# A change to a kernel

A Trainium2 kernel in raw Bass. Each change is traced through the code before it is run; then its result is given, and at the end why.

## The inputs

From the reference program:

~~~python
D_MODEL = 1024
BATCH = 1
SEQ = 256
DEPTH = 2
N_EVEN = (DEPTH + 1) // 2
N_ODD = DEPTH // 2
SB_HEADS = 8
SB_HEAD_DIM = 64
SB_WIDTH = SB_HEADS * SB_HEAD_DIM
Q_BLOCK = 128
CONV_WIDTH = D_MODEL // 2
CONV_KERNEL = 31
EVEN_IN = 3 * SB_WIDTH + 2 * CONV_WIDTH
EVEN_MIX = SB_WIDTH + CONV_WIDTH
POOL_WINDOWS = (2, 4, 8, 16)
POOL_GROUP = D_MODEL // len(POOL_WINDOWS)
N_EXPERTS = 64
TOP_K = 8
N_GROUPS = 8
TOPK_GROUPS = 4
EXPERT_FF = 256
SHARED_FF = 256
ROUTED_SCALE = 2.5
MOE_BLOCK = 256
EPS = 1e-6
kernel_name = "hybrid_sb_conformer_pool_moe_adaln"
_drawn_inputs = setup_inputs
def setup_inputs(seed: int = 0) -> dict:
    key = jax.random.key(seed)
    ks = jax.random.split(key, 26)
    f32 = jnp.float32
    D = D_MODEL
    nrm = lambda k, shape, fan: jax.random.normal(k, shape, f32) * (fan ** -0.5)
    rnd = lambda k, shape, s: s * jax.random.normal(k, shape, f32)
    return {
        "x": jax.random.normal(ks[0], (BATCH, SEQ, D), f32),
        "c": jax.random.normal(ks[1], (BATCH, D), f32),
        "ada_w": rnd(ks[2], (DEPTH, D, 6 * D), 0.01),
        "ada_b": rnd(ks[3], (DEPTH, 6 * D), 0.02),
        "norm1_g": 1.0 + rnd(ks[4], (DEPTH, D), 0.05),
        "norm2_g": 1.0 + rnd(ks[5], (DEPTH, D), 0.05),
        "ev_w_in": nrm(ks[6], (N_EVEN, D, EVEN_IN), D),
        "ev_dw_w": nrm(ks[7], (N_EVEN, CONV_KERNEL, 1, CONV_WIDTH), CONV_KERNEL),
        "ev_dw_b": rnd(ks[8], (N_EVEN, CONV_WIDTH), 0.02),
        "ev_ln_g": 1.0 + rnd(ks[9], (N_EVEN, CONV_WIDTH), 0.05),
        "ev_ln_b": rnd(ks[10], (N_EVEN, CONV_WIDTH), 0.02),
        "ev_w_out": nrm(ks[11], (N_EVEN, EVEN_MIX, D), EVEN_MIX),
        "od_w_in": nrm(ks[12], (N_ODD, D, D), D),
        "od_w_grp": nrm(ks[13], (N_ODD, len(POOL_WINDOWS), POOL_GROUP, POOL_GROUP), POOL_GROUP),
        "od_scale": 1.0 + rnd(ks[14], (N_ODD, D), 0.1),
        "od_w_out": nrm(ks[15], (N_ODD, D, D), D),
        "moe_w_router": nrm(ks[16], (DEPTH, D, N_EXPERTS), D),
        "moe_bias": rnd(ks[17], (DEPTH, N_EXPERTS), 0.01),
        "moe_w1": nrm(ks[18], (DEPTH, N_EXPERTS, D, EXPERT_FF), D),
        "moe_w3": nrm(ks[19], (DEPTH, N_EXPERTS, D, EXPERT_FF), D),
        "moe_w2": nrm(ks[20], (DEPTH, N_EXPERTS, EXPERT_FF, D), EXPERT_FF),
        "sh_w1": nrm(ks[21], (DEPTH, D, SHARED_FF), D),
        "sh_w3": nrm(ks[22], (DEPTH, D, SHARED_FF), D),
        "sh_w2": nrm(ks[23], (DEPTH, SHARED_FF, D), SHARED_FF),
        "final_g": 1.0 + rnd(ks[24], (D,), 0.05),
    }
def setup_inputs(seed=0):
    import zlib
    import numpy as np
    out = dict(_drawn_inputs(seed))
    spreads = {}
    factors = {'norm1_g': 2.785, 'ev_dw_b': 5.718, 'ev_ln_g': 4.267, 'ev_ln_b': 19.397}
    for name, (base, spread) in spreads.items():
        noise = np.random.default_rng([zlib.crc32(name.encode()), seed]).standard_normal(out[name].shape)
        drawn = base * np.exp(spread * noise) if base else spread * noise
        out[name] = __import__('jax').numpy.asarray(drawn.astype(out[name].dtype))
    for name, factor in factors.items():
        out[name] = (out[name] * factor).astype(out[name].dtype)
    return out
~~~

## The kernel

This version passes the check below. Parts that the changes do not touch are left out, as marked.

~~~python
from contextlib import ExitStack
import concourse.bass as bass
from concourse import mybir
F32 = mybir.dt.float32
F32R = mybir.dt.float32r
I32 = mybir.dt.int32
ALU = mybir.AluOpType
ACT = mybir.ActivationFunctionType
AX_X = mybir.AxisListType.X
P = 128
D = 1024
T = 256
TC = T // P
KD = D // P
HEADS, DH = 8, 64
# ... lines 16 to 21 left out
PADP = 16
E = 64
# ... lines 24 to 27 left out
EPS = 1e-6
BIG = 1e30
BLK = 64
MORE = 32
RUN = 4
NMORE = T // MORE
FIXED = 4
WIDE = 8
NARROW = 24
CELLS = 5
def group_columns():
    wide = list(range(FIXED, FIXED + WIDE))
# ... lines 40 to 53 stand in the diff
UNIT = 2048
NSLOT = 12
ROW = 512
SIDE = 3
HB = 256
MTW = P + 2 * RUN
LIST = 64
TRIPS = LIST // RUN
# ... lines 62 to 67 stand in the diff
    def step(self, ins):
        ins.then_inc(self.sem, 1)
        self.n += 1
        return self.n
    def wait(self, upto=None):
        self.eng.wait_ge(self.sem, self.n if upto is None else upto)
def trunk(nc, x_d, vec_d, ada_w, ada_b, ev_w_in, ev_w_out, od_w_in, od_w_grp, od_w_out,
          w_router, moe_bias, w1, w3, w2, s1, s3, s2, final_g, out_d):
    with ExitStack() as ctx:
        def sb(name, shape, dt=F32, where=ctx):
            return where.enter_context(nc.sbuf_tensor(name, shape, dt))
        def sem(name):
            return ctx.enter_context(nc.semaphore(name))
        PS = ctx.enter_context(nc.psum_tensor("PS", [P, 8, 512], F32))
# ... lines 82 to 88 left out
        rows = sb("rows", [P, ROW])
# ... lines 90 to 101 left out
        before = sb("before", [P, P])
# ... lines 103 to 127 left out
        up = sb("up", [P, KD, PADP + T], where=mixer)
# ... lines 129 to 136 left out
        xg = [xn[:].rearrange("p b (k s) -> p (b k) s", s=GW), xg1[:]]
# ... lines 138 to 141 left out
        hot = sb("hot", [P, 2, TC, GW], F32R)
        idw = sb("idw", [P, 2, TC, MTW], F32R)
        hotT = sb("hotT", [P, TC, MTW], F32R)
# ... lines 145 to 162 left out
        wsp = sb("wsp", [P, TC, 2, E + 1], F32R)
# ... lines 164 to 183 left out
        place = sb("place", [P, T])
# ... lines 185 to 270 left out
        class Flow:
            def __init__(self, tag, layer):
                self.base, self.layer = 0, layer
                self.hot_ready = sem(f"{tag}_hot_ready")
# ... lines 275 to 289 left out
        run_up_free = [[sem(f"run{l}_up_free{j}") for j in range(RUN)] for l in range(2)]
        run_down_free = [[sem(f"run{l}_down_free{j}") for j in range(RUN)] for l in range(2)]
        run_up_landed = [sem(f"run{l}_up_landed") for l in range(2)]
        run_down_landed = [sem(f"run{l}_down_landed") for l in range(2)]
        EXPERTS = [(g, j) for g in range(NG) for j in range(len(COLUMNS[g]))]
        FIRST = [EXPERTS.index((g, 0)) for g in range(NG)]
        RUN_CELL = [(len(EXPERTS) - 1 + j) % CELLS for j in range(RUN)]
        OWNER = [max(n for n in range(1, len(EXPERTS)) if (n - 1) % CELLS == cell) for cell in RUN_CELL]
# ... lines 298 to 300 left out
        PARAM_BANK = {(0, 0): 7, (1, 0): 4, (0, 1): 4, (1, 1): 7}
# ... lines 302 to 308 left out
        even_units = (list(zip(ada(0, 0) + sect(0, "gate", "val"), range(12)))
                      + list(zip(sect(0, "k", "q", "v"), range(6)))
                      + [(unit, turning[n % 9]) for n, unit in enumerate(ada(0, 1) + ada(1, 0))]
                      + list(zip(ada(0, 2, range(6)), (10, 11, 0, 1, 2, 3)))
                      + [(("out", 0, i), 6 + i) for i in range(4)]
                      + list(zip(ada(0, 2, range(6, KD)), (12, 13)))
                      + list(zip(ada(1, 1), (4, 5, 14, 10, 11, 0, 1, 2)))
                      + [(("shared", 0, i), NSLOT + i) for i in range(2)])
        odd_units = (list(zip(ada(1, 2, range(4)), (12, 13, 14, 0)))
                     + list(zip(sect(1, "low", "high"), (1, 3, 6, 7))) + [(("grp", 1, 0), 9)]
                     + list(zip([("out", 1, i) for i in range(4)], (4, 2, 5, 10)))
                     + list(zip(ada(1, 2, range(4, KD)), (6, 7, 8, 11)))
# ... lines 321 to 336 left out
        def placed(units):
            rows = []
            for unit, s in units:
                uses[s] += 1
                rows.append((unit, s, occupant[s]))
                at[unit] = (s, 16 * uses[s])
                occupant[s] = last_use(unit)
            return rows
        def ring_place(n, kind):
            return 3 * ((n - 1) % CELLS) + kind
        def given_back(l, n, kind):
            return (main[l].up_filled if kind < 2 else main[l].down_filled), EXPERTS[n][0] + 1
        expert_uses = []
        for l, units in enumerate((even_units, odd_units)):
            schedule.append(placed(units))
            expert_uses.append(list(uses))
            schedule[l].append(list(occupant))
            for n in range(1, len(EXPERTS)):
# ... lines 355 to 358 left out
            for cell in RUN_CELL:
                for i in range(3):
                    occupant[3 * cell + i] = "run up" if i < 2 else "run down"
# ... lines 362 to 377 left out
        def slot_view(s, rows):
            return ring[:, s, :].rearrange("p (k n) -> p k n", k=rows)
# ... lines 380 to 390 left out
        def _(sp):
            sp.dma_start(x[:], x_d.rearrange("(c p) d -> p c d", p=P)).then_inc(x_landed, 16)
            last_trips = []
            def wait_occupant(who):
                if who == "run up":
                    sp.wait_ge(main[0].up_filled, last_trips[0] + NG)
                elif who == "run down":
                    sp.wait_ge(main[0].down_filled, last_trips[0] + NG)
                elif who is not None:
                    sp.wait_ge(*who)
            def load_expert(l, s, i, e, landing):
                sp.dma_start(ring[:, s, :],
                             (w1, w3, w2)[i][l, bass.ds(e, 1)].rearrange("o (p k) n -> p (o k n)", p=P)
                             ).then_inc(landing, 16)
            def place_free(n, kind):
                return 2 * EXPERTS[n - CELLS][0] + (kind == 2) if n > CELLS else -1
# ... lines 407 to 415 left out
            def load_fixed(l, order, prev):
                for n, kind in order:
# ... lines 418 to 422 left out
            def load_groups(l, gs, prev):
                who, tiles = {}, []
                for g in gs:
                    for j, c in enumerate(COLUMNS[g]):
# ... lines 427 to 440 left out
            def load(rows):
                for unit, s, who in rows:
# ... lines 443 to 451 left out
            for l in range(2):
# ... lines 453 to 461 left out
                for g in range(4, NG):
# ... lines 463 to 468 left out
                last_trips.append(trips)
                with sp.Fori(0, trips) as i:
                    who = []
                    for j in range(RUN):
                        c = sp.value_load(ctl[0:1, bass.ds(i * RUN + (TAB_C + j), 1)], min_val=0, max_val=E)
                        who.append(sp.value_load(ctl[0:1, bass.ds(c + TAB_O, 1)], min_val=0, max_val=E - 1))
                    for j in range(RUN):
# ... lines 476 to 478 left out
                    for j in range(RUN):
                        sp.wait_ge(run_down_free[l][j], i + 1)
# ... lines 481 to 483 left out
        def _(pool):
# ... lines 485 to 517 left out
            const(nc.gpsimd.iota(blkno[:], pattern=[[MORE, NMORE]], base=0, channel_multiplier=0,
# ... lines 519 to 521 left out
            for first, lower_cap, cap in reversed(BLOCK_STEPS):
                put(caps[:], ALU.is_ge, -first, [[0, NMORE]], 1, float(MORE * lower_cap))
                put(steps[:], ALU.not_equal, 1 - first, [[0, 1]], 1, float(cap - lower_cap))
            const(nc.gpsimd.iota(number[:], pattern=[[0, 1]], base=0, channel_multiplier=1,
                                allow_small_or_imprecise_dtypes=True))
            const(nc.gpsimd.iota(bias_row[:, 0:FIXED], pattern=[[-AHEAD, FIXED]], base=6 * AHEAD, channel_multiplier=0,
                                allow_small_or_imprecise_dtypes=True))
            nc.gpsimd.iota(bias_row[:, FIXED:E], pattern=[[-1, E - FIXED]], base=-FIXED, channel_multiplier=0,
                           allow_small_or_imprecise_dtypes=True).then_inc(sort_consts, 1)
            pool.wait_ge(att_taken, 4)
            nc.gpsimd.iota(place[:], pattern=[[1, T]], base=0, channel_multiplier=0,
                           allow_small_or_imprecise_dtypes=True).then_inc(place_ready, 1)
            pool.wait_ge(x_added, 2 * TC)
            nc.gpsimd.memset(up[:, :, 0:PADP], 0.0)
# ... lines 536 to 538 left out
        def _(act):
# ... lines 540 to 542 left out
            nc.scalar.activation(condr[:], vec[:, V_C:V_C + KD].unsqueeze(2).to_broadcast([P, KD, 32]), ACT.Silu
# ... lines 544 to 633 left out
                nc.scalar.activation(mixT[:, 4 + m, :], sig[:, m, :], ACT.Silu, scale=vec[:, V_LG + m:V_LG + m + 1],
                                     bias=vec[:, V_LB + m:V_LB + m + 1]).then_inc(conv_mix, 1)
            attended(0)
            exponentials(1)
            copy_gate(0, 0)
            attended(1)
            def gather_out(f, filled, gp, part, bank=7):
                act.wait_ge(f.gather_filled, filled)
                for k in range(2 * part, 2 * part + 2):
                    ins = nc.scalar.activation(xg[gp][:, k, :], PS[:, bank, (k % 2) * GW:(k % 2 + 1) * GW],
                                               ACT.Identity, scale=scl[:, 1, k:k + 1], bias=shf[:, 1, k:k + 1])
                ins.then_inc(f.gather_taken, 1)
            def run_gather_out(f, i, j):
                act.wait_ge(f.gather_filled, i * 2 + (2 * NG + 1 + j))
                for k in range(4 * j, 4 * j + 4):
                    ins = nc.scalar.activation(xg[0][:, k, 0:P], PS[:, 7, (k % 4) * P:(k % 4 + 1) * P],
                                               ACT.Identity, scale=scl[:, 1, k:k + 1], bias=shf[:, 1, k:k + 1])
                ins.then_inc(f.gather_taken, 1)
            def silu(f, pr):
                act.wait_ge(f.up_filled, pr + (f.base + 1))
                nc.scalar.activation(hid[:], PS[:, 6, 0:FF], ACT.Silu).then_inc(f.silu_ready, 1)
            def turn_out(f, pr, width):
                act.wait_ge(f.turn_filled, pr + (f.base + 1))
                nc.scalar.copy(hotT[:, :, 0:width], PS[:, 4, :].rearrange("p (c n) -> p c n", c=TC)[:, :, 0:width]
                               ).then_inc(f.turn_taken, 1)
            def y_high(f, pr):
                act.wait_ge(f.down_filled, pr + (f.base + 1))
                act.wait_ge(f.slotw_ready, pr + (f.base + 1))
                nc.scalar.activation(yh.rearrange("p (b n) -> p b n", b=2), PS[:, 4:6, :], ACT.Copy,
                                     scale=wslot[:, 0:1]).then_inc(f.y_high, 1)
            def moe(l):
# ... lines 665 to 675 left out
                act.wait_ge(shared_used, 2 * l + 1)
                nc.scalar.activation(shs, PS[:, 5, :], ACT.Silu).then_inc(shared_silu, 1)
                f = main[l]
                for part in range(2):
                    gather_out(f, part + 1, 0, part, 7 - part)
                act.wait_ge(turned_filled, l + 1)
                nc.scalar.copy(whereT[0:E, :], PS[0:E, 0, 0:T])
                nc.scalar.copy(wtsT[0:E, :], PS[0:E, 0, T:2 * T]).then_inc(turned_taken, 1)
                for part in range(2, 4):
                    gather_out(f, part + 1, 0, part, 9 - part)
                def group(g):
                    gp, first = 1 - g % 4 // 2, 2 * (g % 2)
                    silu(f, g)
                    if g < NG - 2:
                        gather_out(f, g * 2 + 5, gp, first)
                    if g == NG - 1:
                        run_gather_out(f, 0, 0)
                    if g in (1, 2):
                        act.wait_ge(gate_filled, 3 * l + 1 + g)
                        nc.scalar.copy(gates[:, 1, (g - 1) * 512:g * 512], PS[:, 5, :]).then_inc(gate_ready, 1)
                    turn_out(f, g, P + 2 * len(COLUMNS[g]))
                    if g < NG - 2:
                        gather_out(f, g * 2 + 6, gp, first + 1)
                    y_high(f, g)
                for g in range(NG):
                    group(g)
                act.wait_ge(ctl_ready, l + 1)
                trips = act.value_load(ctl[0:1, 0:1], min_val=1, max_val=TRIPS - 2)
                with act.Fori(0, trips) as i:
                    run_gather_out(f, i, 1)
                    silu(f, i + NG)
                    turn_out(f, i + NG, MTW)
                    y_high(f, i + NG)
                    run_gather_out(f, i + 1, 0)
            moe(0)
            square_sums(2)
            modulate(2, range(4))
            for i in range(KD):
# ... lines 714 to 716 left out
                nc.scalar.copy(up[:, i, PADP:], piece_bank(NEVEN + i)).then_inc(proj_taken, 1)
# ... lines 718 to 730 left out
        def _(dve):
            own = Chain(dve, dve_step)
            V = nc.vector
            def scale_x(n, cs=range(TC)):
                for c in cs:
# ... lines 736 to 741 left out
                    else:
                        for h in range(2):
                            cols = slice(h * 512, (h + 1) * 512)
                            V.scalar_tensor_tensor(out=x[:, c, cols], in0=x[:, c, cols], scalar=stat[:, c:c + 1],
                                                   in1=gates[:, 0, cols], op0=ALU.mult, op1=ALU.mult
# ... lines 747 to 764 left out
            def take_row(l, g):
# ... lines 766 to 773 left out
                else:
                    ins = V.tensor_copy(rows[:], row)
                ins.then_inc(row_taken, 1)
            def params(l, which):
                dve.wait_ge(cols_filled, PARAM_ORDER.index((l, which)) + 1)
                cols = PS[:, PARAM_BANK[l, which], :].rearrange("p (i r) -> p r i", i=4)
# ... lines 780 to 782 left out
                own.step(V.tensor_tensor(halves(shf[:, which, :]), cols[:, 0:64:32], halves(vec[:, bias:bias + KD]),
                                         ALU.add))
                own.step(V.tensor_tensor(halves(scl[:, which, :]), cols[:, 64:128:32],
# ... lines 786 to 800 left out
            def route(l):
# ... lines 802 to 809 left out
                for par in range(2):
                    for c in range(TC):
                        own.step(V.tensor_copy(idw[:, par, c, 0:P], ident[:]))
                own.step(V.memset(ctl[0:1, TAB_O + E:TAB_O + E + 1], 0))
                own.step(V.memset(where[:, :, E:E + 1], -1.0))
                own.step(V.memset(wsp[:, :, :, E:E + 1].bitcast(F32), 0.0))
# ... lines 816 to 825 left out
                for c in range(TC):
                    cs = slice(c * GROUPS, (c + 1) * GROUPS)
                    other = gsc[:, cs].unsqueeze(1).to_broadcast([P, GROUPS, GROUPS])
                    self_ = gsc[:, cs].unsqueeze(2).to_broadcast([P, GROUPS, GROUPS])
# ... lines 830 to 844 left out
                own.step(V.tensor_tensor(bz_g, bz_g, grank[:].unsqueeze(2).to_broadcast(by_group), ALU.mult))
                own.wait()
                own.step(V.tensor_tensor(bz_g, bz_g, goff[:].unsqueeze(2).to_broadcast(by_group), ALU.add))
# ... lines 848 to 889 left out
            def count_blocks(l):
# ... lines 891 to 893 left out
                own.step(V.tensor_copy(wsp[:, :, 0, 0:E], PS[:, 2, 0:TC * E].rearrange("p (c e) -> p c e", c=TC)))
                own.wait()
                own.step(V.tensor_tensor(wsp[:, :, 1, 0:E], PS[:, 2, 0:TC * E].rearrange("p (c e) -> p c e", c=TC),
                                         wsp[:, :, 0, 0:E].bitcast(F32), ALU.subtract))
# ... lines 898 to 907 left out
            def block_list(l):
                dve.wait_ge(list_filled, l + 1)
                own.step(V.tensor_copy(ctl[0:1, TAB_C:TAB_C + LIST], PS[0:1, 3, 8:8 + LIST]))
                own.step(V.scalar_tensor_tensor(out=over[0:1, :], in0=PS[0:1, 3, 8 + LIST:8 + 2 * LIST], scalar=-1.0,
                                                in1=slotno[0:1, :], op0=ALU.mult, op1=ALU.add))
                own.step(V.tensor_scalar(ctlf[0:1, 1:1 + TRIPS], PS[0:1, 3, 8:8 + LIST:RUN], E - 0.5, None,
                                         ALU.is_lt))
                own.wait()
                own.step(V.tensor_scalar(ctl[0:1, TAB_B:TAB_B + LIST], over[0:1, :], float(FIRST_BLOCK), NMORE - 1.0,
                                         ALU.add, ALU.min))
                own.step(V.tensor_reduce(ctlf[0:1, 0:1], ctlf[0:1, 1:1 + TRIPS], AX_X, ALU.add))
# ... lines 919 to 938 stand in the diff
                         dve.value_load(ctl[0:1, bass.ds(i * RUN + (TAB_B + j), 1)], min_val=0, max_val=NMORE - 1))
                        for j in range(RUN)]
            def one_hot_run(f, entries):
                for j, (col, b) in enumerate(entries):
                    for c in range(TC):
                        V.tensor_scalar(hot[:, 0, c, j * MORE:(j + 1) * MORE], place[:, bass.ds(b * MORE, MORE)],
                                        where[:, c, bass.ds(col, 1)], None, ALU.is_equal)
                    for c in range(TC):
# ... lines 947 to 958 stand in the diff
                V.tensor_tensor(hid[:], PS[:, 6, FF:2 * FF], hid[:], ALU.mult
                                ).then_inc(f.hidden_ready, 1)
                dve.wait_ge(f.hidT_filled, pr + (f.base + 1))
                V.tensor_copy(hidT[:], PS[:, 6, 0:2 * P].rearrange("p (m s) -> p m s", m=2)).then_inc(f.hidT_taken, 1)
            def y_low(f, pr):
                dve.wait_ge(f.y_high, pr + (f.base + 1))
                V.scalar_tensor_tensor(out=yl.rearrange("p (b n) -> p b n", b=2), in0=PS[:, 4:6, :],
                                       scalar=wslot[:, 0:1], in1=yh.bitcast(F32).rearrange("p (b n) -> p b n", b=2),
                                       op0=ALU.mult, op1=ALU.subtract).then_inc(f.y_split, 1)
            def moe(l):
                f = main[l]
# ... lines 970 to 979 left out
                for g in range(2):
                    one_hot(g, unsorted).then_inc(f.hot_ready, 1)
# ... lines 982 to 986 left out
                dve.wait_ge(shared_filled, l + 1)
                for m in range(2):
                    V.tensor_tensor(shid[m], PS[:, 4, m * T:(m + 1) * T], shs[:, m * T:(m + 1) * T], ALU.mult
                                    ).then_inc(shared_hidden, 1)
                if l == 0:
                    dve.wait_ge(place_ready, 1)
                for g in range(2):
                    slot_weight_columns(g)
                dve.wait_ge(shared_hidden, 2 * l + 2)
                for g in range(2, 4):
                    one_hot(g).then_inc(f.hot_ready, 1)
# ... lines 998 to 1004 stand in the diff
                        ins = slot_weight_columns(g + 2)
                        if g < NG - 4:
                            ins = one_hot(g + 4)
                        ins.then_inc(f.hot_ready, 1)
                    elif g == NG - 2:
                        one_hot_run(f, run_entries(0))
                    y_low(f, g)
                for g in range(NG):
                    group(g)
                    if g == 0:
                        block_list(l)
                trips = dve.value_load(ctl[0:1, 0:1], min_val=1, max_val=TRIPS - 2)
# ... lines 1017 to 1023 stand in the diff
                dve.wait_ge(f.gather_taken, trips * 2 + (2 * NG + 1))
                residual(l, 1, lambda c: dve.wait_ge(half_scattered, l + 1) if c == 0
                         else dve.wait_ge(f.scattered, trips + NG))
            scale_x(0)
            take_row(0, 0)
            params(0, 0)
            modulate(0, range(4, KD))
            def conv_input(m):
                dve.wait_ge(proj_taken, m + 1)
                val = PIECES.index(("val", m))
                dve.wait_ge(proj_filled, val + 1)
# ... lines 1035 to 1052 left out
            def log_gates(b):
# ... lines 1054 to 1057 left out
                V.tensor_tensor(lg[:, b], lg[:, b], negmask[:].unsqueeze(1).to_broadcast([P, 4, 384]), ALU.mult
# ... lines 1059 to 1065 left out
            def probabilities(b):
                dve.wait_ge(exp_ready, b + 1)
                V.scalar_tensor_tensor(out=zs[:, b], in0=zs[:, b], scalar=1.0,
                                       in1=mask[:].unsqueeze(1).to_broadcast([P, 4, 384]),
# ... lines 1070 to 1085 left out
            V.tensor_tensor(sig, cv, PS[:, 7, 0:T].unsqueeze(1).to_broadcast([P, MC, T]), ALU.subtract
# ... lines 1087 to 1092 left out
            V.tensor_tensor(sig, sig, PS[:, 7, 0:HB].unsqueeze(1).to_broadcast([P, MC, T]), ALU.mult
# ... lines 1094 to 1106 left out
            for m in range(KD):
                g = m // 2
                dve.wait_ge(proj_taken, NACT_EVEN + m + 1)
                src, step = up[:, m, :], 1
# ... lines 1111 to 1116 left out
                own.step(V.scalar_tensor_tensor(out=pooled[:, m, :], in0=src[:, PADP:], scalar=1.0 / w,
                                                in1=up[:, m, PADP:], op0=ALU.mult, op1=ALU.subtract))
                own.step(V.tensor_tensor(fix[:, 0:w], src[:, PADP:PADP + w], icnt[:, 0:w], ALU.mult))
                own.wait()
                V.tensor_tensor(pooled[:, m, 0:w], fix[:, 0:w], up[:, m, PADP:PADP + w], ALU.subtract
# ... lines 1122 to 1127 left out
        def _(pe):
# ... lines 1129 to 1139 left out
            def ada_units(l, g, ks=range(KD)):
                for k in ks:
                    s = landed_wait(("ada", l, (g, k)))
                    for j in range(4):
                        if g == 1:
                            cols = ring[:, s, j * ROW:(j + 1) * ROW]
                        else:
                            cols = (ring[:, s, j // 2 * D:(j // 2 + 1) * D].rearrange("p (q k) -> p q k", k=KD)
                                    [:, :, j % 2 * 4:j % 2 * 4 + 4])
                        ins = M(PS[32 * j:32 * j + 32, ADA_BANK[l, g], :], condr[:, k, :], cols,
                                start=(k == 0), stop=(k == KD - 1))
                    ins.then_inc(ada_used, 1)
            def param_columns(l, which):
                pe.wait_ge(row_taken, ADA_ORDER.index((l, 2 * which, 0)) // KD + 1)
                for i in range(4):
                    ins = nc.tensor.transpose(PS[:, PARAM_BANK[l, which], i * P:(i + 1) * P], rows[:, i::4], ident[:])
# ... lines 1156 to 1171 left out
            def piece(i, parts, sub, n, kind="col"):
# ... lines 1173 to 1181 left out
            def even_piece(i):
                name, m = PIECES[i]
                piece(i, [("in", 0, (name, hk)) for hk in range(2)], m, 0,
                      "v" if name == "v" else "col").then_inc(proj_filled, 1)
            def output(l, ready):
                for i in range(4):
                    s = landed_wait(("out", l, i))
                    wv = slot_view(s, 2)
                    order = [(r, c, h) for r in range(2) for c in range(TC) for h in range(2)]
                    if i == 3:
                        order.sort(key=lambda o: o[1])
                    for r, c, h in order:
# ... lines 1194 to 1197 left out
                                wv[:, r, h * 512:(h + 1) * 512], start=(kk == 0), stop=(kk == KD - 1))
                        if kk == KD - 1:
                            ins.then_inc(out_filled, 1)
                    if i < 3:
                        ins.then_inc(out_used, 1)
            def gather(f, gp, part, bank=7):
                for k in range(2 * part, 2 * part + 2):
                    o, n = (k % 2) * GW, 0
                    for c in range(TC):
                        for half in (xh, xl):
                            ins = M(PS[:, bank, o:o + GW], half[:, c, k, :], hot[:, gp, c, :],
# ... lines 1209 to 1223 stand in the diff
                            for i in range(2):
                                ins = M(PS[o:o + rows, 6, i * FF:(i + 1) * FF], tokens_in,
                                        first_tiles[i][:, k * FF:(k + 1) * FF], start=(k == 0 and i == 0),
                                        stop=(k == KD - 1), skip_group_check=True)
                            continue
                        w13 = ring[:, s:s + 2, :].rearrange("p j (k n) -> p j k n", k=KD)
                        ins = M(PS[o:o + rows, 6, :], tokens_in, w13[:, :, k, :], start=(k == 0), stop=(k == KD - 1))
                        if freed:
                            ins.then_inc(freed.pop(0), 1)
                ins.then_inc(f.up_filled, 1)
            def turn_hidden(f, hidden_at):
                pe.wait_ge(f.hidden_ready, hidden_at)
                for m in range(2):
                    ins = nc.tensor.transpose(PS[:, 6, m * P:(m + 1) * P], hid[:, m::2], ident[:])
                ins.then_inc(f.hidT_filled, 1)
            def turn(f, n, width):
                o = (n % 2) * P
                for c in range(TC):
# ... lines 1242 to 1249 stand in the diff
                for h in (1, 0):
# ... lines 1251 to 1258 stand in the diff
                                    start=(m == 0), stop=(m == 1))
                ins.then_inc(f.down_filled, 1)
            def scatter(f, split_at, freed=(), first=False):
                freed = list(freed)
                pe.wait_ge(f.y_split, split_at)
                for c in range(TC):
                    for h in range(2):
                        for part in (yh, yl):
                            ins = M(PS[:, 2 * c + h, :], hotT[:, c, 0:P], part[:, h * 512:(h + 1) * 512],
                                    start=first and part is yh, stop=False, skip_group_check=True)
                            if freed:
                                ins.then_inc(freed.pop(0), 1)
                ins.then_inc(f.scattered, 1)
            def run_gather(f, j, freed=()):
                freed = list(freed)
                for k in range(4 * j, 4 * j + 4):
                    o, n = (k % 4) * P, 0
                    for c in range(TC):
                        for part in (xh, xl):
                            ins = M(PS[:, 7, o:o + P], part[:, c, k, :], hot[:, 0, c, 0:P],
                                    start=(n == 0), stop=(n == 3))
                            if freed:
                                ins.then_inc(freed.pop(0), 1)
                            n += 1
                ins.then_inc(f.gather_filled, 1)
            def run_up(f, i):
                pe.wait_ge(run_up_landed[f.layer], (i + 1) * (2 * RUN * 16))
                for k in range(KD):
                    if k % 4 == 0:
                        pe.wait_ge(f.gather_taken, i * 2 + (2 * NG + 1 + k // 4))
                    for j in range(RUN):
                        rows = slice(j * MORE, (j + 1) * MORE)
                        s = 3 * RUN_CELL[j]
                        w13 = ring[:, s:s + 2, :].rearrange("p j (k n) -> p j k n", k=KD)
                        ins = M(PS[rows, 6, :], xg[0][:, k, rows], w13[:, :, k, :], start=(k == 0), stop=(k == KD - 1))
                ins.then_inc(f.up_filled, 1)
            def run_down(f, i):
                pe.wait_ge(f.hidT_taken, i + (NG + 1))
                pe.wait_ge(run_down_landed[f.layer], (i + 1) * (RUN * 16))
                for h in (1, 0):
                    if h == 0:
                        pe.wait_ge(f.turn_taken, i + (NG + 1))
                    for m in range(2):
                        for j in range(RUN):
                            rows = slice(j * MORE, (j + 1) * MORE)
                            ins = M(PS[rows, 4 + h, :], hidT[:, m, rows],
                                    slot_view(3 * RUN_CELL[j] + 2, 2)[:, m, h * 512:(h + 1) * 512],
                                    start=(m == 0), stop=(m == 1))
                ins.then_inc(f.down_filled, 1)
            def moe(l):
# ... lines 1309 to 1360 left out
                pe.wait_ge(f.hot_ready, 2)
# ... lines 1362 to 1373 left out
                for part in range(2, 4):
                    pe.wait_ge(f.gather_taken, part - 1)
                    gather(f, 0, part, 9 - part)
# ... lines 1377 to 1389 left out
                def make_list():
                    pe.wait_ge(over_ready, l + 1)
                    for t, col in enumerate((ones[0:E, 0:1], ahead)):
                        ins = M(PS[0:1, 3, 8 + t * LIST:8 + (t + 1) * LIST], col, over[0:E, :], start=True, stop=True)
# ... lines 1394 to 1403 left out
                def group(g):
                    par, gp = g % 2, g % 4 // 2
                    experts = []
                    for n in range(FIRST[g], FIRST[g] + len(COLUMNS[g])):
                        if n == 0:
                            experts.append([(None, first_up_landed, 32 * (l + 1)), (None, first_up_landed, 32 * (l + 1)),
                                            (None, first_down_landed, 16 * (l + 1))])
                            continue
                        slots = [ring_place(n, i) for i in range(3)]
                        experts.append([(s, landed[s], 16 * (expert_uses[l][s] + (n - 1) // CELLS + 1)) for s in slots])
                    if g == SHARED_AT:
# ... lines 1415 to 1421 stand in the diff
                    if gathers:
                        if par == 0:
                            pe.wait_ge(f.hot_ready, g + 4)
                        else:
                            pe.wait_ge(f.gather_taken, g * 2 + 4)
                        gather(f, 1 - gp, 2 * par)
                    if g == 0:
                        make_list()
                        pe.wait_ge(shared_hidden, 2 * l + 2)
                    if g == 1:
                        pe.wait_ge(ctl_ready, l + 1)
                    if g == NG - 1:
                        pe.wait_ge(f.hot_ready, NG + 3)
                        run_gather(f, 0)
                    if g:
                        scatter(f, g, [run_up_free[l][j] for j in range(RUN) if EXPERTS[OWNER[j]][0] == g], first=(g == 1))
                    if g in (1, 2):
                        gate_rows(l, 1, range(g - 1, g), 6 - g)
                    turn_hidden(f, g + 1)
                    if not gathers:
                        pe.wait_ge(f.hot_ready, g + 3)
                    turn(f, g % 4, P + 2 * len(COLUMNS[g]))
                    if gathers:
                        pe.wait_ge(f.gather_taken, g * 2 + 5)
# ... lines 1446 to 1452 stand in the diff
                with pe.Fori(0, trips) as i:
                    pe.wait_ge(f.gather_taken, i * 2 + (2 * NG + 1))
                    run_gather(f, 1)
                    run_up(f, i)
                    scatter(f, i + NG, run_up_free[l])
                    turn(f, 0, MTW)
                    turn_hidden(f, i + (NG + 1))
                    run_down(f, i)
                    pe.wait_ge(f.hot_ready, i + (NG + 4))
                    run_gather(f, 0, run_down_free[l])
                pe.wait_ge(f.y_high, trips + NG)
                for part in (yh, yl):
                    if part is yl:
                        pe.wait_ge(f.y_split, trips + NG)
                    for c in range(TC):
                        for h in range(2):
                            ins = M(PS[:, 2 * c + h, :], hotT[:, c, 0:P], part[:, h * 512:(h + 1) * 512],
                                    start=False, stop=False, skip_group_check=True)
                        if part is yl and c == 0:
                            ins.then_inc(half_scattered, 1)
                ins.then_inc(f.scattered, 1)
                pe.wait_ge(f.gather_taken, trips * 2 + (2 * NG + 1))
# ... lines 1475 to 1490 left out
            def raw_scores(*heads):
                for h in heads:
                    if h >= 2:
                        pe.wait_ge(z_taken, h - 1)
                    rows = slice(DH * (h % 2), DH * (h % 2) + DH)
                    M(PS[:, 5 + h % 2, 0:T], kT[rows, h // 2, 0:P], qT[rows, h // 2, :], start=True, stop=True)
                    M(PS[:, 5 + h % 2, T:T + P], kT[rows, h // 2, P:T], qT[rows, h // 2, P:T],
# ... lines 1498 to 1592 left out
def kernel(**inputs):
# ... lines 1594 to 1599 left out
    cols = [by_row(a["c"][0])] + [by_row(a["norm1_g"][l]) for l in range(2)]
    cols += [by_row(a["norm2_g"][l]) for l in range(2)] + [by_chunk(a["od_scale"][0])]
    cols += [a["ev_dw_w"][0, :, 0, :].reshape(TAPS, MC, P).transpose(2, 1, 0).reshape(P, MC * TAPS)]
    cols += [by_chunk(a[n][0]) for n in ("ev_dw_b", "ev_ln_g", "ev_ln_b")]
    cols += [by_row(a["ada_b"][l, s * D:(s + 1) * D]) for l in range(2) for s in (0, 1, 3, 4)]
    a["vec"] = np.ascontiguousarray(np.concatenate(cols, axis=1))
# ... lines 1606 to 1611 left out
    for name in _NAMES:
        arrays[f"in_{name}"] = np.ascontiguousarray(a[name])
        args.append(nc.dram_tensor(f"in_{name}", a[name].shape, mybir.dt.from_np(a[name].dtype),
                                   kind="ExternalInput").ap())
    args.append(nc.dram_tensor("out", (T, D), F32, kind="ExternalOutput").ap())
# ... lines 1617 to 1619 left out
~~~

## The check

Each version is built for the chip and then run in the instruction-level simulator with its race detector on. The run must end, and the outputs must be finite and agree with the reference within bounds. A version can fail by a data race, a semaphore race, a deadlock, NaN or inf, wrong values, a read of memory that it has not written, or a refusal by the build. The simulator fills memory that was never written with NaN and refuses most reads of bytes that still belong to an earlier tile.

## Change 1, to the kernel above

~~~diff
--- before.py
+++ after.py
@@ -40,14 +40,22 @@
     middle = list(range(FIXED + WIDE, E - RUN - NARROW))
     narrow = list(range(E - RUN - NARROW, E - RUN))
     order = [[0, 1], [2, 3]]
-    for kind in "WQWQWQWQWQWQWPPPPPPPPPPPPW":
-        cols, n = {"W": (wide, 1), "P": (middle, 2), "Q": (narrow, 4)}[kind]
-        order.append([cols.pop(0) for _ in range(n)])
+    for kind in "VQVQVQVQVVVVPPPPPPPPPPPP":
+        if kind == "V":
+            order.append([wide.pop(0), narrow.pop(0)])
+        else:
+            cols, n = {"P": (middle, 2), "Q": (narrow, 4)}[kind]
+            order.append([cols.pop(0) for _ in range(n)])
     return order
+def group_rows(cols):
+    if len(cols) == 2 and FIXED <= cols[0] < FIXED + WIDE:
+        return [P - MORE, MORE]
+    return [P // len(cols)] * len(cols)
 COLUMNS = group_columns()
 NG = len(COLUMNS)
 SHARED_AT = 10
-BLOCK_STEPS = ((FIXED, 2, 4), (FIXED + WIDE, 4, 2), (E - RUN - NARROW, 2, 1), (E - RUN, 1, 0))
+ROWS = [group_rows(cols) for cols in COLUMNS]
+BLOCK_STEPS = ((FIXED, 2, 3), (FIXED + WIDE, 3, 2), (E - RUN - NARROW, 2, 1), (E - RUN, 1, 0))
 FIRST_BLOCK = 2
 AHEAD = 20000
 ADA = 6 * D
@@ -62,6 +70,8 @@
 TAB_C, TAB_B, TAB_O = 1, 1 + LIST, 1 + 2 * LIST
 GW = 2 * P
 V_C, V_G1, V_G2, V_OS, V_DW, V_DB, V_LG, V_LB, V_AB, V_N = 0, 8, 24, 40, 48, 172, 176, 180, 184, 248
+def strips(first, rows):
+    return [(first, rows - MORE), (first + rows - MORE, MORE)] if rows == 3 * MORE else [(first, rows)]
 class Chain:
     def __init__(self, eng, sem):
         self.eng, self.sem, self.n = eng, sem, 0
@@ -919,20 +929,25 @@
                 own.wait()
                 V.tensor_scalar(ctl[0:1, 0:1], ctlf[0:1, 0:1], 1.0, None, ALU.max).then_inc(ctl_ready, 1)
             def one_hot(g, table=where):
-                cols = COLUMNS[g]
-                rows = P // len(cols)
-                for c in range(TC):
-                    for j, col in enumerate(cols):
-                        o = (g % 2) * P + j * rows
+                for c in range(TC):
+                    o = (g % 2) * P
+                    for col, rows in zip(COLUMNS[g], ROWS[g]):
                         numbers = slotno[:, 0:rows] if rows <= E else place[:, 0:rows]
                         ins = V.tensor_scalar(hot[:, g % 4 // 2, c, o:o + rows], numbers,
                                               table[:, c, col:col + 1], None, ALU.is_equal)
+                        o += rows
                 return ins
             def slot_weight_columns(g):
                 cols = COLUMNS[g]
-                for c in range(TC):
-                    ins = V.tensor_copy(idw[:, g % 2, c, P:P + 2 * len(cols)].rearrange("p (s e) -> p s e", s=2),
-                                        wsp[:, c, :, cols[0]:cols[0] + len(cols)].bitcast(F32))
+                n = len(cols)
+                for c in range(TC):
+                    if cols[-1] - cols[0] == n - 1:
+                        ins = V.tensor_copy(idw[:, g % 2, c, P:P + 2 * n].rearrange("p (s e) -> p s e", s=2),
+                                            wsp[:, c, :, cols[0]:cols[0] + n].bitcast(F32))
+                    else:
+                        for j, col in enumerate(cols):
+                            ins = V.tensor_copy(idw[:, g % 2, c, P + j:P + 2 * n:n].unsqueeze(2),
+                                                wsp[:, c, :, col:col + 1].bitcast(F32))
                 return ins
             def run_entries(i):
                 return [(dve.value_load(ctl[0:1, bass.ds(i * RUN + (TAB_C + j), 1)], min_val=0, max_val=E),
@@ -947,12 +962,14 @@
                         ins = V.tensor_copy(idw[:, 0, c, P + j:MTW:RUN].unsqueeze(2),
                                             wsp[:, c, :, bass.ds(col, 1)].bitcast(F32))
                 ins.then_inc(f.hot_ready, 1)
-            def slot_weights(f, pr, n):
+            def slot_weights(f, pr, sizes):
                 dve.wait_ge(f.turn_taken, pr + (f.base + 1))
-                for j in range(n):
-                    rows = slice(j * (P // n), (j + 1) * (P // n))
+                first, n = 0, len(sizes)
+                for j, size in enumerate(sizes):
+                    rows = slice(first, first + size)
                     ins = V.tensor_reduce(wslot[rows, :], hotT[rows, :, P + j:P + 2 * n:n].bitcast(F32),
                                           mybir.AxisListType.XY, ALU.add)
+                    first += size
                 ins.then_inc(f.slotw_ready, 1)
             def hidden(f, pr):
                 dve.wait_ge(f.silu_ready, pr + (f.base + 1))
@@ -998,7 +1015,7 @@
                 rank_blocks(l)
                 def group(g):
                     hidden(f, g)
-                    slot_weights(f, g, len(COLUMNS[g]))
+                    slot_weights(f, g, ROWS[g])
                     if g < NG - 1:
                         dve.wait_ge(f.turn_filled, g + 1)
                     if g < NG - 2:
@@ -1017,7 +1034,7 @@
                 with dve.Fori(0, trips) as i:
                     entries = run_entries(i + 1)
                     hidden(f, i + NG)
-                    slot_weights(f, i + NG, RUN)
+                    slot_weights(f, i + NG, [MORE] * RUN)
                     dve.wait_ge(f.turn_filled, i + (NG + 1))
                     one_hot_run(f, entries)
                     y_low(f, i + NG)
@@ -1209,15 +1226,15 @@
                                     start=(n == 0), stop=(n == 3))
                             n += 1
                 ins.then_inc(f.gather_filled, 1)
-            def up(f, gp, first_slot, experts, freed=()):
+            def up(f, gp, first_slot, experts, sizes, freed=()):
                 freed = list(freed)
-                rows = P // len(experts)
+                starts = [sum(sizes[:j]) for j in range(len(sizes))]
                 for slots in experts:
                     for _, sm, val in slots[0:2]:
                         pe.wait_ge(sm, val)
                 for k in range(KD):
-                    for j, slots in enumerate(experts):
-                        o = j * rows
+                    for o, rows, slots in [(o, rows, slots) for first, size, slots in zip(starts, sizes, experts)
+                                           for o, rows in strips(first, size)]:
                         s = slots[0][0]
                         tokens_in = xg[gp][:, k, first_slot + o:first_slot + o + rows]
                         if s is None:
@@ -1242,8 +1259,8 @@
                     ins = M(PS[:, 4, c * HB:c * HB + width], hot[:, n // 2, c, o:o + P], idw[:, n % 2, c, 0:width],
                             start=True, stop=True)
                 ins.then_inc(f.turn_filled, 1)
-            def down(f, experts, hidden_at):
-                rows = P // len(experts)
+            def down(f, experts, sizes, hidden_at):
+                starts = [sum(sizes[:j]) for j in range(len(sizes))]
                 pe.wait_ge(f.hidT_taken, hidden_at)
                 for slots in experts:
                     pe.wait_ge(slots[2][1], slots[2][2])
@@ -1251,8 +1268,8 @@
                     if h == 0:
                         pe.wait_ge(f.turn_taken, hidden_at)
                     for m in range(2):
-                        for j, slots in enumerate(experts):
-                            o = j * rows
+                        for o, rows, slots in [(o, rows, slots) for first, size, slots in zip(starts, sizes, experts)
+                                               for o, rows in strips(first, size)]:
                             ins = M(PS[o:o + rows, 4 + h, :], hidT[:, m, o:o + rows],
                                     (first_tiles[2].rearrange("p (k n) -> p k n", k=2) if slots[2][0] is None
                                      else slot_view(slots[2][0], 2))[:, m, h * 512:(h + 1) * 512],
@@ -1415,7 +1432,7 @@
                         shared_down()
                     if par == 0:
                         pe.wait_ge(f.gather_taken, g * 2 + 4)
-                    up(f, gp, par * P, experts, [run_down_free[l][j] for j in range(RUN) if EXPERTS[OWNER[j]][0] == g - 1])
+                    up(f, gp, par * P, experts, ROWS[g], [run_down_free[l][j] for j in range(RUN) if EXPERTS[OWNER[j]][0] == g - 1])
                     if g == 0:
                         cumulate()
                     gathers = g < NG - 2
@@ -1446,7 +1463,7 @@
                         gather(f, 1 - gp, 2 * par + 1)
                     if g in (1, 2):
                         pe.wait_ge(gate_ready, 3 * l + 1 + g)
-                    down(f, experts, g + 1)
+                    down(f, experts, ROWS[g], g + 1)
                 for g in range(NG):
                     group(g)
                 trips = pe.value_load(ctl[0:1, 0:1], min_val=1, max_val=TRIPS - 2)
~~~

### Trace

1. The hunks, in order.
 - `group_columns`: new letter string, with `V` pairing one wide and one narrow column. `group_rows`, `ROWS` and `BLOCK_STEPS` (wide cap 4 becomes 3) are added or altered. `NG`, `EXPERTS`, `FIRST` and `OWNER` follow from them.
 - `strips`: cuts 96 rows into 64 and 32.
 - `one_hot`: offsets in `hot` come from `ROWS`. `slot_weight_columns` gains a per-column branch into `idw`.
 - `slot_weights`: takes sizes, writes `wslot`, reads `hotT`. Its two callers change.
 - `up`: strips into PSUM bank 6.
 - `down`: strips into banks 4 and 5.
 - Callers of `up` and `down` pass `ROWS[g]`. The `freed` list expressions stay as they were.

2. Column counts. `wide` is 4..11 (8), `middle` 12..35 (24), `narrow` 36..59 (24). The new string holds 8 V, 4 Q and 12 P. Narrow use is 8 + 16 = 24, wide 8, middle 24, so no pop fails. The letters number 24 and `NG` goes from 28 to 26. `EXPERTS` still has 4 + 16 + 16 + 24 = 60 entries. Groups 2, 4, 6, 8 are V, 3, 5, 7, 9 are Q, 10..13 are V, 14..25 are P.

3. Caps. V rows are `[96, 32]`, so wide has three blocks of 32 and narrow one. `BLOCK_STEPS` gives the fills 64, 96, 64, 32 below columns 4, 12, 36, 60, and steps +1, -1, -1, -1. These agree with the rows.

4. Does `one_hot` read `place` before it is written? 96 > `E`, so `place[:, 0:96]` is used, first for group 2. In layer 0 that call follows `dve.wait_ge(place_ready, 1)`. Groups 0 and 1 have 64 rows and use `slotno`. Closed.

5. `slot_weight_columns` for V, columns 4 and 36, n = 2: j = 0 writes `P`, `P+2`; j = 1 writes `P+1`, `P+3`. The contiguous form's `(s e)` layout puts s = 0 at P, P+1 and s = 1 at P+2, P+3, which is the same. `slot_weights` reads `P + j:P + 2 * n:n`, the pair for column j, on partitions 0:96 and 96:128. The layouts match, and the increment sits on the last copy of a strict FIFO queue.

6. Matmul strips. `strips(0, 96)` gives (0, 64), (64, 32); the narrow one gives (96, 32). Each starts on a 32-partition boundary, and `run_up` already writes at 96. The Trainium skill's PSUM page says a first matmul clears its bank over the quadrants it writes, so `start=(k == 0)` on disjoint quadrants of bank 6 destroys nothing. Banks 4 and 5 in `down` behave likewise.

7. `NG % 4` changes from 0 to 2, so the last two groups, now 24 and 25, use `gp` 0, the buffers the run also uses. Does the run overwrite live data?
 - `one_hot_run(f, run_entries(0))` in DVE group 24 follows `dve.wait_ge(f.turn_filled, g + 1)`, so turn 24 has read `hot[:, 0, :, 0:P]` and `idw[:, 0]`. Turn 25 reads the P:2P half and `idw[:, 1]`.
 - `run_gather_out(f, 0, 0)` writes `xg[0][:, 0:4, 0:P]`. Its gather is issued after `up(25)`, which reads columns P:2P, and `up(24)` is earlier still. The skill states that matmuls complete in program order, so `gather_filled` covers both.
 - Bank 7: at g = 24 PE waits `gather_taken` for 52 = 4 + 2 * 24, so everything is taken.
 No overwrite here.

8. `hot_ready` counts. 2, then 4, then one for each of g = 0..23 gives 28, then the run's gives 29. PE at g = 25 waits for `NG + 3` = 29. At g = 22 it waits for 26, which is met after DVE group 21. Consistent.

9. The `freed` lists under the new grouping. `RUN_CELL = [(len(EXPERTS) - 1 + j) % CELLS ...]` = (59 + j) % 5 = 4, 0, 1, 2. `OWNER` is the largest n ≤ 59 with (n - 1) % 5 equal to the cell: 55, 56, 57, 58. In the old grouping group 27 held only expert 59, group 26 held 57 and 58, group 25 held 55 and 56. In the new one group 25 holds 58 and 59, group 24 holds 56 and 57, group 23 holds 54 and 55. So the owner groups are now 23, 24, 24, 25, where they were 25, 25, 26, 26.

10. Is each run semaphore still incremented before the loop?
 - `run_up_free[l][j]` rides on `scatter(f, g, [... EXPERTS[OWNER[j]][0] == g], ...)`: j = 0 at g = 23, j = 1, 2 at g = 24, j = 3 at g = 25. All four occur.
 - `run_down_free[l][j]` rides on `up(..., [... EXPERTS[OWNER[j]][0] == g - 1])`: j = 0 at g = 24, j = 1, 2 at g = 25, j = 3 at g = 26. `for g in range(NG)` ends at 25, so the j = 3 increment is never emitted before the loop.

11. Does another printed line supply it? Between the last `group` call and `with pe.Fori(0, trips)` only the `trips` load appears. Inside the trip, `run_gather(f, 0, run_down_free[l])` increments all four, but as the trip's last action.

12. The consumer in trip 0. SP runs `for j in range(RUN): sp.wait_ge(run_down_free[l][j], i + 1)`, so at i = 0, j = 3 it needs 1 and the value is 0. The w2 loads for j = 0, 1, 2 are issued, giving `run_down_landed` at most 48. PE in trip 0 passes `run_up`, scatter, turn and `turn_hidden`, then `run_down` waits `pe.wait_ge(run_down_landed[f.layer], (i + 1) * (RUN * 16))` = 64. The increment SP needs comes after that wait on PE. SP waits on PE and PE waits on SP. `trips` has `min_val=1` and `ctl[0:1, 0:1]` is formed with `ALU.max` against 1.0, so trip 0 always runs, whatever the routing.

13. Earlier stops. `SHARED_AT` 10 is still a one-wide-expert position, now a V group. Expert loads go by expert index, which the 60 entries preserve, but the bodies of `load_fixed` and `load_groups` are left out, so their waits cannot be checked. No printed line gives a race or bad read before the run.

14. Forecast: the circular wait in layer 0's first run trip is certain on every schedule. The changed arithmetic in steps 3 to 8 closes, so a wait that never ends between SP and PE should be the first failure.

Verdict before the run: it deadlocks (chance of passing: 3 in 100).

### Result

The version deadlocked.

~~~text
DeadlockException: Deadlock detected!
simulate(): machine quiescent with 43 timeline(s) still parked — deadlock:
  core 0 I-1417: parked on SemWait { wait: SyncWait { sync_type: semaphore, id: 241, ant_name: Some("run0_down_free3"), wait_mode: sem_ge_reg, wait_value: None, wait_reg: Some("SP_tmp_1380") }, receive_overhead_ns: 0 }
  core 0 I-2948: parked on SemWait { wait: SyncWait { sync_type: semaphore, id: 132, ant_name: Some("x_added"), wait_mode: sem_ge_imm, wait_value: Some(4), wait_reg: None }, receive_overhead_ns: 35 }
  core 0 I-3472: parked on SemWait { wait: SyncWait { sync_type: semaphore, id: 210, ant_name: Some("main0_down_filled"), wait_mode: sem_ge_reg, wait_value: None, wait_reg: Some("Activation_tmp_3465") }, receive_overhead_ns: 4 }
  core 0 I-5374: parked on SemWait { wait: SyncWait { sync_type: semaphore, id: 211, ant_name: Some("main0_y_high"), wait_mode: sem_ge_reg, wait_value: None, wait_reg: Some("DVE_tmp_5249") }, receive_overhead_ns: 7 }
  core 0 I-9414: parked on SemWait { wait: SyncWait { sync_type: semaphore, id: 248, ant_name: Some("run0_down_landed"), wait_mode: sem_ge_reg, wait_value: None, wait_reg: Some("PE_tmp_9411") }, receive_overhead_ns: 29 }
[cut]
~~~

## Trying a fix

Steps 10 and 12 found it: SP is parked on `run0_down_free3`, PE on `run0_down_landed`. `OWNER[3]` 58 falls in last group 25, which no later `up` follows. Its own `down` must release the slot at expert 58's last w2 read; the matmul after it already carries `down_filled`.

~~~diff
--- before.py
+++ after.py
@@ -1260,5 +1260,6 @@
                             start=True, stop=True)
                 ins.then_inc(f.turn_filled, 1)
-            def down(f, experts, sizes, hidden_at):
+            def down(f, experts, sizes, hidden_at, freed=()):
+                freed = list(freed)
                 starts = [sum(sizes[:j]) for j in range(len(sizes))]
                 pe.wait_ge(f.hidT_taken, hidden_at)
@@ -1275,4 +1276,6 @@
                                      else slot_view(slots[2][0], 2))[:, m, h * 512:(h + 1) * 512],
                                     start=(m == 0), stop=(m == 1))
+                            if freed and h == 0 and m == 1:
+                                ins.then_inc(freed.pop(0), 1)
                 ins.then_inc(f.down_filled, 1)
             def scatter(f, split_at, freed=(), first=False):
@@ -1464,5 +1467,6 @@
                     if g in (1, 2):
                         pe.wait_ge(gate_ready, 3 * l + 1 + g)
-                    down(f, experts, ROWS[g], g + 1)
+                    down(f, experts, ROWS[g], g + 1,
+                         [run_down_free[l][j] for j in range(RUN) if EXPERTS[OWNER[j]][0] == g == NG - 1])
                 for g in range(NG):
                     group(g)
~~~

In group 25 the matmul with `h == 0`, `m == 1` for expert 58 now raises the fourth semaphore once, after its last read of the slot, so SP can issue the fourth w2 load and `run_down_landed` reaches 64. Later trips keep their counts. The risk is what the deadlock hid: the run with smaller wide caps, layer 1's left-out loads and the final values. The printed counts fit, so a pass is likely. Chance of passing: 87 in 100.

The patched version passed the check.

The pass confirms that the added release cures the fault, values included; the patched version was not run on a chip. "must release" is too strong: SP could instead wait once for `main[l].down_filled` at `NG` and ask `i` of j = 3, a way not run. No part of the change is given up. The list handed to `down` fits one release: a second would fall on the matmul that carries `down_filled`.

## Why change 1 failed

The rule: a release that rides on the group after its owner's is emitted only if that group exists; where it does not, another instruction that does not itself depend on the wait must make the release, or the wait must not count it. In the kernel before the change, expert 59 sat alone in group 27, so the owners were in groups 25 and 26 and every `run_down_free` release fell at g = 26 or 27. A chip would hang too: the Trainium skill's page on debugging hangs names unsatisfiable semaphore waits as a cause.

The trace in hindsight. The forecast was right, and steps 9 to 12 decided it. Step 5 misplaces an increment: for every V group `one_hot(g + 4)` follows the copies (`if g < NG - 4`), so `hot_ready` rides on the last `tensor_scalar` of `one_hot`, not on the last copy; it still comes after the copies in the same queue. Step 12's loads for j = 0, 1, 2, and so the value 48, rest on left-out lines of the SP loop, and the message prints no value. The fourth load and the 64 of the try rest on the same lines; the patched run ended, so the wait for 64 was met. Step 13's doubt about `load_fixed` and `load_groups` and the closings of steps 3 to 8 on values were left open by the first run, which ended before any output was compared. The patched version passed with both layers, which bears out those closings, apart from step 5's increment, and shows no fault from the left-out loads, for the inputs of the check.

To carry over. When a change regroups work items, recompute which iteration emits each release tied to an owner's group by a condition such as `== g - 1`, and check that an owner in the last group is released too, by another instruction.
